# A change to a kernel

A Trainium2 kernel in Tile. Each change is traced through the code before it is run; then its result is given, and at the end why.

## The inputs

From the reference program:

~~~python
D_MODEL = 1024
BATCH = 1
SEQ = 256
DEPTH = 2
PLE_DIM = 256
N_EVEN = (DEPTH + 1) // 2
N_ODD = DEPTH // 2
D_CONV_A = D_MODEL // 2
CONV_A_WIDTH = 3
GDN_HEADS = 4
GDN_DK = D_MODEL // 8
GDN_DV = D_MODEL // 8
GDN_CONV_WIDTH = 4
GDN_CHUNK = 64
DIFF_HEADS = 4
DIFF_DH = D_MODEL // 16
DIFF_QBLK = 128
NUM_BUCKETS = 32
MAX_DISTANCE = 128
D_CONF = D_MODEL // 2
CONF_WIDTH = 31
D_FF = 11 * D_MODEL // 4
N_EXPERTS = 8
TOP_K = 2
D_FF_EXPERT = 7 * D_MODEL // 2
MOE_BLOCK = 256
EPS = 1e-6
EV_WIDTHS = (D_CONV_A, D_CONV_A, D_CONV_A,
             GDN_HEADS * GDN_DK, GDN_HEADS * GDN_DK, GDN_HEADS * GDN_DV,
             GDN_HEADS * GDN_DV, GDN_HEADS, GDN_HEADS)
EV_IN = 3 * D_CONV_A + 2 * GDN_HEADS * GDN_DK + 2 * GDN_HEADS * GDN_DV + 2 * GDN_HEADS
EV_OUT = D_CONV_A + GDN_HEADS * GDN_DV
OD_WIDTHS = (DIFF_HEADS * 2 * DIFF_DH, DIFF_HEADS * 2 * DIFF_DH, DIFF_HEADS * 2 * DIFF_DH, 2 * D_CONF)
OD_IN = 3 * DIFF_HEADS * 2 * DIFF_DH + 2 * D_CONF
~~~

The reference program's inputs, by name, type and shape:

~~~text
x: float32 [1, 256, 1024]
p: float32 [2, 1, 256, 256]
norm_mix_g: float32 [2, 1024]
norm_ffn_g: float32 [2, 1024]
norm_ple_g: float32 [2, 1024]
final_norm_g: float32 [1024]
ev_w_in: float32 [1, 1024, 3592]
ev_conv_a: float32 [1, 3, 512]
ev_gdn_conv: float32 [1, 4, 1536]
ev_gdn_A_log: float32 [1, 4]
ev_gdn_dt_bias: float32 [1, 4]
ev_gdn_norm_g: float32 [1, 128]
ev_w_out: float32 [1, 1024, 1024]
od_w_in: float32 [1, 1024, 2560]
od_lambda: float32 [1, 4, 64]
od_diff_norm_g: float32 [1, 128]
od_conf_dw_w: float32 [1, 31, 512]
od_conf_dw_b: float32 [1, 512]
od_conf_ln_g: float32 [1, 512]
od_conf_ln_b: float32 [1, 512]
od_w_out: float32 [1, 1024, 1024]
rel_bias: float32 [32, 4]
ffn_w_gate_up: float32 [1, 1024, 5632]
ffn_w_down: float32 [1, 2816, 1024]
moe_router: float32 [1, 1024, 8]
moe_w_gate_up: float32 [1, 8, 1024, 7168]
moe_w_down: float32 [1, 8, 3584, 1024]
ple_w_proj: float32 [2, 256, 1024]
ple_w_gate: float32 [2, 1024, 1024]
~~~

## The kernel

This version passes the check below. Parts that the changes do not touch are left out, as marked.

~~~python
import math
from contextlib import ExitStack
import concourse.bass as bass
import concourse.tile as tile
from concourse import mybir
from concourse._compat import with_exitstack
F32 = mybir.dt.float32
F32R = mybir.dt.float32r
I32 = mybir.dt.int32
AF = mybir.ActivationFunctionType
ALU = mybir.AluOpType
AX = mybir.AxisListType
MUL, ADD, SUB, MAX = ALU.mult, ALU.add, ALU.subtract, ALU.max
P = 128
D = 1024
T = 256
NB = 2
KT = D // P
EPS = 1e-6
DFF = 2816
DFE = 3584
NE = 8
LEVELS = (2, 4, 8, 16, 32, 64)
BL = 384
NEG = -1.0e30
LAMBDA_INIT = 0.8 - 0.6 * math.exp(-0.3)
# ... lines 27 to 33 left out
    c0 = c[:, C_L0:]
# ... lines 35 to 43 left out
    oh = np.zeros((33, BL), np.float32)
# ... lines 45 to 53 left out
_COLUMNS = [("norm_mix_g", "mix"), ("norm_ffn_g", "ffn"), ("norm_ple_g", "ple"), ("ev_conv_a", "conva"), ("ev_gdn_conv", "gconv"),
            ("od_conf_dw_w", "dw"), ("od_conf_dw_b", "cb"), ("od_conf_ln_g", "lng"), ("od_conf_ln_b", "lnb")]
_ROWS = ["ev_gdn_dt_bias", "ev_gdn_A_log", "ev_gdn_norm_g", "od_diff_norm_g", "od_lambda", "final_norm_g"]
_SMALL = [n for n, _ in _COLUMNS] + _ROWS
AT = {"mix": 0, "ffn": 16, "ple": 32, "conva": 48, "gconv": 60, "dw": 108, "cb": 232, "lng": 236, "lnb": 240}
N_COL = 244
N_ROW = (4 + 4 + 128, 128 + 256, 1024)
def pack_small(given):
    import numpy as np
    cols = np.concatenate([np.asarray(given[n]).reshape(-1, P) for n, _ in _COLUMNS], 0)
    row = np.concatenate([np.asarray(given[n]).reshape(1, -1) for n in _ROWS], 1)
    return np.ascontiguousarray(cols.T), row
# ... lines 66 to 71 left out
):
    nc = tc.nc
    pe, act, dve, pool, sync = nc.tensor, nc.scalar, nc.vector, nc.gpsimd, nc.sync
    cp = ctx.enter_context(tc.tile_pool(name="cp", bufs=1))
    wr = ctx.enter_context(tc.tile_pool(name="wr", bufs=1))
    gp = ctx.enter_context(tc.tile_pool(name="gp", bufs=1))
    ar = ctx.enter_context(tc.tile_pool(name="ar", bufs=1))
    dr = ctx.enter_context(tc.tile_pool(name="dr", bufs=1, space=bass.MemoryType.DRAM))
    ps = ctx.enter_context(tc.tile_pool(name="ps", bufs=1, space=bass.MemoryType.PSUM))
    def pa(name, shape=(P, 512)):
        return ps.tile(list(shape), F32, tag="a", name=name, bufs=4)
    def s2(name, shape, dt=F32):
        return ar.tile(list(shape), dt, tag="s2", name=name, bufs=S2_BUFS)
    def py(name, shape=(P, 512)):
        return ps.tile(list(shape), F32, tag="y", name=name, bufs=2)
    def pt(name, shape=(P, 512)):
        return ps.tile(list(shape), F32, tag="t", name=name, bufs=2)
    h = cp.tile([P, NB, D], F32, name="h")
    xv = x.rearrange("o (b p) d -> p (o b) d", p=P)
    cst = cp.tile([P, C_L0], F32, name="cst")
    prm = cp.tile([P, N_COL], F32, name="prm")
# ... lines 93 to 96 left out
    ident = cst[:, C_ID : C_ID + P]
    stU = cst[:, C_STU : C_STU + P]
    iota = cst[:, C_IO : C_IO + P]
    iota8 = cst[:, C_IO8 : C_IO8 + NE]
    ones = cp.tile([P, P], F32, name="ones")
    pool.memset(ones, 1.0)
    pool.memset(ar.tile([P, PAD], F32, name="pad"), 0.0)
    def pcol(name, i):
        at = AT[name] + i
        return prm[:, at : at + 1]
    def wsplit(raw, name):
        n, per = raw.shape[1], math.prod(raw.shape[2:])
        step = max(1, min(n, SPL_COLS // per))
        res = []
        for i in range(0, n, step):
            shape = [P, min(step, n - i)] + list(raw.shape[2:])
            wh = wr.tile(shape, F32R, tag="wh", name=f"h_{name}_{i}", bufs=SPL_BUFS)
            wl = wr.tile(shape, F32R, tag="wl", name=f"l_{name}_{i}", bufs=SPL_BUFS)
            last["wcopy"] = act.copy(wh, raw[:, i : i + step])
            last["wsplit"] = dve.tensor_tensor(wl, raw[:, i : i + step], wh.bitcast(F32), SUB)
            res += [(wh[:, j], wl[:, j]) for j in range(shape[1])]
        return res
    early, last = {}, {}
    def after(*names):
        stack = ExitStack()
        for n in names:
            stack.enter_context(tc.issue_after(last[n].ins))
        return stack
    def wraw(view, shape, name, tag=None):
        raw = early.pop(name, None)
        if raw is None:
            if tag:
                raw = gp.tile([P] + list(shape), F32, tag=tag, name=f"r_{name}", bufs=XT_BUFS)
            else:
                raw = wr.tile([P] + list(shape), F32, tag="raw", name=f"r_{name}", bufs=RAW_BUFS)
            sync.dma_start(raw, view)
        return raw
    def wload(view, shape, name, tag=None):
        return wsplit(wraw(view, shape, name, tag), name)
    def mm(o, a, b, start, stop, shared=False):
        last["mm"] = pe.matmul(o, a, b, start=start, stop=stop, skip_group_check=shared)
    def mm3(o, a, b, start, stop, shared=False):
        mm(o, a[0], b[0], start, False, shared)
        mm(o, a[0], b[1], False, False, shared)
        mm(o, a[1], b[0], False, stop, shared)
    def mm3s(triples, start, stop):
        for o, a, b in triples:
            mm(o, a[0], b[0], start, False)
        for o, a, b in triples:
            mm(o, a[1], b[0], False, False)
        for o, a, b in triples:
            mm(o, a[0], b[1], False, stop)
    def parts(shape, tag, name, pool_, bufs=1):
        return (pool_.tile(shape, F32R, tag=tag + "h", name=name + "h", bufs=bufs),
                pool_.tile(shape, F32R, tag=tag + "l", name=name + "l", bufs=bufs))
    def split(dst, src, scale=None):
        if scale is None:
            last["high"] = act.copy(dst[0], src)
            last["split"] = dve.tensor_tensor(dst[1], src, dst[0].bitcast(F32), SUB)
        else:
            last["high"] = act.activation(dst[0], src, AF.Copy, scale=scale)
            last["split"] = dve.scalar_tensor_tensor(dst[1], src, scale, dst[0].bitcast(F32), MUL, SUB)
    def sub2(pr, *idx):
        return pr[0][idx], pr[1][idx]
    uid = [0]
    def rsqrt(v, n):
        uid[0] += 1
        y = gp.tile([P, n], F32, tag=f"rq{n}", name=f"rq{uid[0]}", bufs=2)
        t = gp.tile([P, n], F32, tag=f"rt{n}", name=f"rt{uid[0]}", bufs=2)
        dve.tensor_scalar(t.bitcast(I32), v.bitcast(I32), 1, None, ALU.logical_shift_right)
        dve.tensor_scalar(y.bitcast(I32), t.bitcast(I32), -1, 0x5F3759DF, MUL, ADD)
        for _ in range(3):
            dve.scalar_tensor_tensor(t, y, -0.5, y, MUL, MUL)
            dve.tensor_tensor(t, t, v, MUL)
            last["rsqrt"] = dve.scalar_tensor_tensor(y, t, 1.5, y, ADD, MUL)
        return y
    HALF = (slice(0, 512), slice(512, 1024))
    BLOCKS = [(b, n) for b in range(NB) for n in range(2)]
    PIECES = [(b, c, 512) for c in (0, 512) for b in range(NB)]
    def sum_sq(ss, name, b, i):
        junk = s2(f"jk_{name}{b}{i}", [P, 512])
        act.activation(junk, h[:, b, HALF[i]], AF.Square, accum_out=ss[:, i : i + 1])
    def inv_root(ss, name, n):
        m = gp.tile([P, n], F32, tag=f"ms{n}", name=f"ms_{name}", bufs=2)
        ss = ss.rearrange("q (b i) -> q b i", i=2)
        dve.tensor_tensor(m, ss[:, :, 0], ss[:, :, 1], ADD)
        dve.tensor_scalar(m, m, 1.0 / D, EPS, MUL, ADD)
        return rsqrt(m, n)
    def inv_rms(name, b):
        ss = gp.tile([P, 2], F32, tag="ss", name=f"ss_{name}{b}", bufs=2)
        for i in range(2):
            sum_sq(ss, name, b, i)
        return inv_root(ss, f"{name}{b}", 1)
    def transpose_h(gname, k):
        q = (pt, py)[k // 4](f"nt_{gname}_{k}", (P, 2, T))
        for b in range(NB):
            for j in range(2):
                pe.transpose(q[:, j, b * P : (b + 1) * P], h[:, b, (k + j) * P : (k + j + 1) * P], ident)
        return q
    def gained(xT, gname, k):
        q = transpose_h(gname, k)
        for j in range(2):
            split(sub2(xT, slice(None), k + j), q[:, j, :], scale=pcol(gname[:3], 8 * int(gname[3]) + k + j))
    def late_norm_T(gname):
        xT = parts([P, KT, T], "xT", f"x_{gname}", gp, bufs=XT_BUFS)
        for k in range(0, KT, 2):
            gained(xT, gname, k)
        return xT, [inv_rms(gname, b) for b in range(NB)]
    def halves_norm_T(gname):
        xT = parts([P, KT, T], "xT", f"x_{gname}", gp, bufs=XT_BUFS)
        ss = gp.tile([P, NB * 2], F32, name=f"ss_{gname}")
        def half_done(i):
            for k in (4 * i, 4 * i + 2):
                gained(xT, gname, k)
            last[gname, i, "high"], last[gname, i, "low"] = last["high"], last["split"]
            for b in range(NB):
                sum_sq(ss[:, 2 * b : 2 * b + 2], gname, b, i)
        def roots():
            rr = inv_root(ss, gname, NB)
            return [rr[:, b : b + 1] for b in range(NB)]
        return xT, half_done, roots
    def spread(r, name):
        q = pt(f"sp_{name}", (P, T))
        for b in range(NB):
            mm(q[:, b * P : (b + 1) * P], r[b].to_broadcast([P, P]), ident, True, True)
        rB = gp.tile([P, T], F32, tag="rB", name=f"rB_{name}")
        act.copy(rB, q)
        return rB, rB[:, None, :].to_broadcast([P, 2, T])
    def tview(w, r0, nr, c0, ncol):
        return w[r0 : r0 + nr, c0 : c0 + ncol].rearrange("(k q) c -> q k c", q=P)
    def proj_T(w, c0, xT, name):
        wt = [wload(tview(w, k * P, 4 * P, c0, 512), (4, 512), f"{name}{k}") for k in (0, 4)]
        banks = [pa(f"{name}a", (P, 2, T)), pa(f"{name}b", (P, 2, T))]
        for k in range(KT):
            for c in range(4):
                mm3(banks[c // 2][:, c % 2, :], sub2(wt[k // 4][k % 4], slice(None), slice(c * P, c * P + P)), sub2(xT, slice(None), k),
                    k == 0 and c % 2 == 0, k == KT - 1, True)
        return banks
    def proj_tok(w, c0, xT, name):
        banks = [pa(f"{name}_{b}") for b in range(NB)]
        for k0 in range(0, KT, 4):
            wt = wload(tview(w, k0 * P, 4 * P, c0, 512), (4, 512), f"{name}{k0}")
            for k in range(k0, k0 + 4):
                for b in range(NB):
                    mm3(banks[b], sub2(xT, slice(None), k, slice(b * P, b * P + P)), wt[k - k0], k == 0, k == KT - 1)
        return banks
    def proj4(w, src, name, order, halves=(), pieces=PIECES, pins={}):
        banks = {(b, c): (pa if c % 512 == 0 else py)(f"{name}_{b}{c}", (P, n)) for b, c, n in pieces}
        def add(piece, k, w, c0, start, stop):
            b, c, n = piece
            mm3(banks[b, c], src(k, slice(b * P, b * P + P)), sub2(w, slice(None), slice(c - c0, c - c0 + n)), start, stop)
# ... lines 248 to 262 left out
    def of(xT):
        return lambda k, s: sub2(xT, slice(None), k, s)
    def add_proj(w, src, name, order, scale=None):
        for (b, c), q in sorted(proj4(w, src, name, order).items()):
            s = slice(c, c + 512)
            if scale is None:
                last["h"] = dve.tensor_tensor(h[:, b, s], q, h[:, b, s], ADD)
            else:
                dve.scalar_tensor_tensor(h[:, b, s], q, scale[b], h[:, b, s], MUL, ADD)
    def ple_T(i, bank, mark=""):
        pr = wraw(p[i, 0].rearrange("(b q) c -> q b c", q=P), (NB, 256), f"pr{i}{mark}")
        pT = (s2(f"pTh{i}{mark}", [P, 2, T], F32R), s2(f"pTl{i}{mark}", [P, 2, T], F32R))
        q = bank(f"pp{i}{mark}", (P, 2, T))
        for k in range(2):
            for b in range(NB):
                pe.transpose(q[:, k, b * P : (b + 1) * P], pr[:, b, k * P : (k + 1) * P], ident)
        split(pT, q)
        return pT
    def ple_proj(i, pT, mark=""):
        raw = wraw(tview(ple_w_proj[i], 0, 2 * P, 0, D), (2, D), f"pj{i}{mark}")
# ... lines 283 to 292 left out
        banks, res = {}, [[None, None] for b in range(NB)]
        def product(b, n, bank=pa):
            q = banks[b, n] = bank(f"pj{i}_{b}{n}{mark}")
            for k in range(2):
                mm3(q, sub2(pT, slice(None), k, slice(b * P, b * P + P)), wt[k, n], k == 0, k == 1)
        def copy(b, n):
            res[b][n] = s2(f"pj{i}{b}{n}{mark}", [P, 512])
            act.copy(res[b][n], banks[b, n])
        return product, copy, res
    def ple(i, o, tail=None, mark="", norm=None):
        xT, r = norm or late_norm_T(f"ple{i}{mark}")
        pieces = LAST_PIECES if tail else PIECES
        pins = {2: [(f"ple{i}", 0, "high"), (f"ple{i}", 0, "low")]} if norm else {}
        banks = proj4(ple_w_gate[i], of(xT), f"pg{i}{mark}", (0, 2), (4,), pieces, pins)
        order = pieces if tail else sorted(pieces)
        gate = {}
        def sigmoid(j):
            if j < len(order):
                b, c, n = order[j]
                gate[j] = s2(f"pg{i}{b}{c}{mark}", [P, n])
                last["sigmoid"] = act.activation(gate[j], banks[b, c], AF.Sigmoid, scale=r[b])
# ... lines 314 to 322 left out
    def layer0_mixer():
        with tc.tile_pool(name="l0", bufs=1) as lp:
            W = ev_w_in[0]
            row = lp.tile([P, N_ROW[0]], F32, name="row")
            pool.dma_start(row, row_in[0:1, 0 : N_ROW[0]].to_broadcast([P, N_ROW[0]]))
            cst0 = lp.tile([P, C_N - C_L0], F32, name="cst0")
# ... lines 329 to 332 left out
            def small(name, shape=(P, NB, 4)):
                return lp.tile(list(shape), F32, name=name)
            def pz(n, name):
                return (py, pt)[n](name, (P, 4, P))
            def col4(t):
                return t[:, :, None].to_broadcast([P, 4, P])
# ... lines 339 to 349 left out
            sg = [lp.tile([P, 512], F32, name=f"sg{b}") for b in range(NB)]
# ... lines 351 to 382 left out
            for n in range(NB):
# ... lines 384 to 394 left out
                dve.tensor_tensor(decT[n], pdt, upI[:, None, :].to_broadcast([P, 4, P]), MUL)
            def conv_silu(nm, seg):
                res = []
                for j, bank in enumerate(proj_T(W, 1536 + 512 * seg, xT, f"in_{nm}")):
# ... lines 399 to 407 left out
                return lambda hd, n: res[hd // 2][:, hd % 2, n * P : (n + 1) * P]
            def rows(src, n, name):
                q = pz(n, name)
                for hd in range(4):
                    pe.transpose(q[:, hd, :], src(hd, n), ident)
                return q
            def sums(q, dst, name):
                jk = s2(name, [P, 4, P])
                for hd in range(4):
                    act.activation(jk[:, hd, :], q[:, hd, :], AF.Square, accum_out=dst[:, hd : hd + 1])
# ... lines 418 to 420 left out
            for n in range(NB):
                q = rows(kT, n, f"pkt{n}")
                sums(q, nk[:, n], f"jkk{n}")
                krow.append(lp.tile([P, 4, P], F32, name=f"krow{n}"))
# ... lines 425 to 431 left out
            for n in range(NB):
                Ti.append(lp.tile([P, 4, P], F32, name=f"Ti{n}"))
# ... lines 434 to 436 left out
            for n in range(NB):
# ... lines 438 to 443 left out
                tt = lp.tile([P, 4, 64], F32, tag="Ym", name=f"tt{n}", bufs=2)
# ... lines 445 to 450 left out
                act.copy(U[n], pu)
            def pairs(t, b, half):
                return t.rearrange("q u (m two b) -> q (u m) two b", two=2, b=b)[:, :, half, :]
            for lv, b in enumerate(LEVELS):
                last = lv == len(LEVELS) - 1
                for n in range(NB):
# ... lines 457 to 459 left out
                    Ym = lp.tile([P, 4, 64], F32, tag="Ym", name=f"Ym{b}{n}", bufs=2)
# ... lines 461 to 551 left out
            rs = lp.tile([P, T], F32, name="rs")
# ... lines 553 to 567 left out
    def layer0_ffn():
        with tc.tile_pool(name="ffn", bufs=1) as lp:
            W = ffn_w_gate_up[0]
# ... lines 571 to 582 left out
            for c in range(nt // 2):
                wt = []
                for k in (0, 4):
                    raw = wr.tile([P, 4, 2, 256], F32, tag="raw", name=f"r_gu{c}{k}", bufs=RAW_BUFS)
# ... lines 587 to 602 left out
    def spare(name):
        return ("xTh", "xTl")[SPARE.index(name) % 2] if name in SPARE else None
    def gate_up_view(e, c, k):
        c0, n = CHUNKS[c]
        rows = moe_w_gate_up[0][e][k * P : (k + 1024 // n) * P].rearrange("q (j c) -> q j c", j=2)[:, :, c0 : c0 + n]
        return rows if n == 1024 else rows.rearrange("(t q) j c -> q t j c", q=P)
    def gate_up_shape(c):
        n = CHUNKS[c][1]
        return (2, n) if n == 1024 else (2, 2, n)
    def gate_up_raw(e, c, k):
        name = f"gu{e}_{c}_{k}"
        raw = early.pop(name, None)
# ... lines 615 to 617 left out
        if tag:
            raw = gp.tile([P, *gate_up_shape(c)], F32, tag=tag, name=f"r_{name}", bufs=XT_BUFS)
        else:
            raw = wr.tile([P, *gate_up_shape(c)], F32, tag="raw", name=f"r_{name}", bufs=RAW_BUFS)
        view = gate_up_view(e, c, k)
# ... lines 623 to 628 left out
    def layer1_mixer():
        with tc.tile_pool(name="l1", bufs=1) as lp:
            W = od_w_in[0]
# ... lines 632 to 634 left out
            tb = lp.tile([33, 4], F32, name="tb")
            dve.memset(tb[32:33, :], NEG)
            act.dma_start(tb[0:32, :], rel_bias)
            oh = lp.tile([33, BL], F32, name="oh")
            act.dma_start(oh, oh_in)
            tbp, ohr = parts([33, 4], "tb", "tb", lp), lp.tile([33, BL], F32R, name="ohr")
            split(tbp, tb)
            act.copy(ohr, oh)
            bd = dr.tile([4, P * BL + BL], F32, name="bd")
# ... lines 644 to 655 left out
            row1 = lp.tile([P, N_ROW[1]], F32, name="row1")
            pool.dma_start(row1, row_in[0:1, N_ROW[0] : N_ROW[0] + N_ROW[1]].to_broadcast([P, N_ROW[1]]))
            lv = row1[:, 128:384].rearrange("q (a two c) -> q a two c", a=2, two=2)
            lpr = lp.tile([P, 2, 64], F32, name="lpr")
            dve.tensor_tensor(lpr, lv[:, :, 0, :], lv[:, :, 1, :], MUL)
            le = lp.tile([P, 2], F32, name="le")
            dve.tensor_reduce(le, lpr, AX.X, ADD)
            act.activation(le, le, AF.Exp)
            nlam = lp.tile([P, 1], F32, name="nlam")
            dve.tensor_tensor(nlam, le[:, 1:2], le[:, 0:1], SUB)
            dve.tensor_scalar(nlam, nlam, -LAMBDA_INIT, None, ADD)
            gB = lp.tile([P, P], F32, name="gB1")
            act.mul(gB, row1[:, 0:128], 1.0 - LAMBDA_INIT)
            cg = [lp.tile([P, 2, T], F32, name=f"cg{j}") for j in range(2)]
            cc = [lp.tile([P, 2, T], F32, name=f"cc{j}") for j in range(2)]
# ... lines 671 to 676 left out
            def conformer_conv():
                banks = {}
                for c, first in enumerate(CONV_DVE):
                    for sft in range(first, 31):
                        if sft == first:
                            banks[c] = pa(f"cv{c}", (P, T))
                        if (sft - first) % 4 == 0:
                            dg = lp.tile([P, 4, P], F32, tag="dg", name=f"dg{c}{sft}", bufs=2)
# ... lines 685 to 702 left out
            sso = lp.tile([P, NB, 4], F32, name="sso1")
            for n in range(NB):
                nk = P * (n + 1)
                for hp in (0, 2):
# ... lines 707 to 715 left out
                    nmx = lp.tile([P, 2, 2], F32, tag="nmx", name=f"nmx{n}{hp}", bufs=2)
                    z = lp.tile([P, 2, 2], F32, tag="z", name=f"z{n}{hp}", bufs=2)
# ... lines 718 to 743 left out
            so = lp.tile([P, 8], F32, name="so1")
# ... lines 745 to 767 left out
            var = lp.tile([P, NB], F32, name="var")
# ... lines 769 to 786 left out
    def layer1_moe(pT):
        lp = ctx.enter_context(tc.tile_pool(name="moe", bufs=1))
        wrt = lp.tile([P, KT, NE], F32, name="wrt")
        act.dma_start(wrt, moe_router[0].rearrange("(k q) c -> q k c", q=P))
        product, copy, pj1 = ple_proj(1, pT)
        todo, made = list(BLOCKS), []
        xT = gp.tile([P, KT, T], F32, tag="xTh", name="x_ffn1", bufs=XT_BUFS)
        ss = gp.tile([P, NB * 2], F32, name="ss_ffn1")
# ... lines 795 to 801 left out
                    dve.tensor_scalar(xT[:, k + j, :], q[:, j, :], pcol("ffn", 8 + k + j), None, MUL)
# ... lines 803 to 807 left out
        def some_products(n):
            for _ in range(n):
                made.append(todo.pop(0))
                product(*made[-1])
# ... lines 812 to 816 left out
        WG, WD = moe_w_gate_up[0], moe_w_down[0]
# ... lines 818 to 825 left out
        def sm(name, shape=(P, NB, NE), dt=F32):
            return lp.tile(list(shape), dt, name=name)
        def split_h(b, i):
            split(hsp[b][i], h[:, b, HALF[i]], scale=r[b])
        def top(name, L):
            m, v, vm, o = sm(name + "m", (P, NB, 1)), sm(name + "v"), sm(name + "vm", (P, NB, 1)), sm(name + "o")
            dve.tensor_reduce(m, L, AX.X, MAX)
            dve.tensor_tensor(v, L, m.to_broadcast([P, NB, NE]), ALU.is_equal)
            dve.tensor_tensor(v, v, iota8[:, None, :].to_broadcast([P, NB, NE]), MUL)
            dve.tensor_reduce(vm, v, AX.X, MAX)
            dve.tensor_tensor(o, v, vm.to_broadcast([P, NB, NE]), ALU.is_equal)
            return m, o
        with after("r", "l0"):
            m1, o1 = top("a", pl)
        L = sm("L")
        dve.scalar_tensor_tensor(L, o1, -3.0e38, pl, MUL, ADD)
        m2, o2 = top("b", L)
        Mk = sm("Mk")
        last["Mk"] = dve.tensor_tensor(Mk, o1, o2, ADD)
# ... lines 845 to 849 left out
        mm(pr[:, 1, :], ones, Mk[:, 0, :], True, False)
        mm(pr[:, 1, :], stU, Mk[:, 1, :], False, True)
        pos = sm("pos")
        dve.scalar_tensor_tensor(pos, pr, 1.0, Mk, ADD, MUL)
        with after("mm"):
            some_products(PRODUCTS[2])
        def gather(pair):
            oh = s2(f"oh{pair}", [P, NB, 2, P], F32R)
            for b in range(NB):
                for j in range(2):
                    e = 2 * pair + j
                    last["oh"] = dve.tensor_scalar(oh[:, b, j, :], iota, pos[:, b, e : e + 1], None, ALU.is_equal)
            if pair == 0:
                with after("oh"):
                    for b in range(NB):
                        split_h(b, 1)
                last["h1"], last["l1"] = last["high"], last["split"]
            xe = parts([P, KT, T], "xT", f"xe{pair}", gp, bufs=XT_BUFS)
            for k in range(0, KT, 2):
                q = (py if pair == 0 and k >= 4 else pt)(f"xg{pair}{k}", (P, 2, T))
                for j in range(2):
                    n = 0
                    for b in range(NB):
                        for part in hsp[b][k // 4]:
                            mm(q[:, j, :], part[:, (k % 4 + j) * P : (k % 4 + j + 1) * P], oh[:, b].rearrange("q a c -> q (a c)"), n == 0, n == 3)
                            n += 1
                for j in range(2):
                    split(sub2(xe, slice(None), k + j), q[:, j, :], scale=pcol("ffn", 8 + k + j))
            q = pt(f"oq{pair}", (P, 2, NB, P))
            for j in range(2):
                for b in range(NB):
                    pe.transpose(q[:, j, b, :], oh[:, b, j, :].bitcast(F32), ident)
            ohT = s2(f"ohT{pair}", [P, 2, NB, P], F32R)
            act.copy(ohT, q)
            return xe, ohT
        first = gather(0)
        with after("mm"):
            some_products(PRODUCTS[3])
        with after("h1"):
            for bn in made:
                copy(*bn)
        cnt, G = sm("cnt", (P, 1), I32), sm("G")
        def gates():
            g1, g2, cmx = sm("g1", (P, NB, 1)), sm("g2", (P, NB, 1)), sm("cmx", (P, 1))
            dve.tensor_tensor(g2, m2, m1, SUB)
            dve.tensor_tensor(g2, g2, rr[:, :, None], MUL)
            act.activation(g2, g2, AF.Exp)
            dve.tensor_scalar(g1, g2, 1.0, None, ADD)
            dve.reciprocal(g1, g1)
            dve.tensor_tensor(g2, g2, g1, MUL)
            dve.tensor_tensor(G, o1, g1.to_broadcast([P, NB, NE]), MUL)
            dve.tensor_tensor(o2, o2, g2.to_broadcast([P, NB, NE]), MUL)
            dve.tensor_tensor(G, G, o2, ADD)
            q = pt("cnt", (P, NE))
            for b in range(NB):
                mm(q, ones, Mk[:, b, :], b == 0, b == NB - 1)
            dve.tensor_reduce(cmx, q, AX.X, MAX)
            dve.tensor_copy(cnt, cmx)
        def gate_up_weights(e, c):
            step = 1024 // CHUNKS[c][1]
            for k in range(0, KT, step):
                if (e, c, k) == (0, 0, 0):
                    wt = first_weights
                else:
                    with after("l1", "h1") if (e, c, k) == (0, 0, 1) else ExitStack():
                        wt = wsplit(gate_up_raw(e, c, k), f"{e}_{c}_{k}")
                for t in range(step):
                    for j in range(2):
                        yield k + t, j, wt[j] if step == 1 else sub2(wt[t], slice(None), j)
        def gate_up(e, c, xe, mid):
            ns = CHUNKS[c][1] // 512
            banks = [[pa(f"m{nm}{e}{c}{i}") for i in range(ns)] for nm in "gu"]
            xs = slice((e % 2) * P, (e % 2) * P + P)
            for k, j, wt in gate_up_weights(e, c):
                if (k, j) == (MID, 0):
                    mid()
                mm3s([(banks[j][i], sub2(xe, slice(None), k, xs), sub2(wt, slice(None), slice(i * 512, i * 512 + 512))) for i in range(ns)],
                     k == 0, k == KT - 1)
            def activate():
                res = []
                with after("wcopy", "wsplit"):
                    for i in range(ns):
                        sg = s2(f"msg{e}{c}{i}", [P, 512])
                        act.activation(sg, banks[0][i], AF.Silu)
                        dve.tensor_tensor(sg, banks[1][i], sg, MUL)
                        res.append(sg)
                return res
            return activate
        def h_T(e, c, sgs):
            res = []
            for i, sg in enumerate(sgs):
                q = pt(f"mt{e}{c}{i}", (P, 4, P))
                for g in range(2):
                    for k in range(2):
                        pe.transpose(q[:, 2 * g + k, :], sg[:, 256 * g + k : 256 * g + 256 : 2], ident)
                hT = (s2(f"mhh{e}{c}{i}", [P, 4, P], F32R), s2(f"mhl{e}{c}{i}", [P, 4, P], F32R))
                split(hT, q)
                res += [sub2(hT, slice(None), k) for k in range(4)]
            return res
        def down(e, c, hT, yb, between):
            c0, n = CHUNKS[c]
            res = None
            for g in range(n // 256):
                nm = f"d{e}_{c}_{g}"
                view = WD[e][c0 + g * 256 : c0 + g * 256 + 256].rearrange("(q k) c -> q k c", k=2)
                wt = wload(view, (2, D), nm, spare(nm))
                for i in range(2):
                    mm3s([(yb[half], hT[2 * g + i], sub2(wt[i], slice(None), HALF[half])) for half in range(2)],
                         c == g == i == 0, c == len(CHUNKS) - 1 and g == n // 256 - 1 and i == 1)
                if g == n // 512 - 1 and between:
                    res = between()
            return res
        def combine(e, yb, ohT, half):
            s = slice(half * 512, half * 512 + 512)
            yp = (s2(f"yh{e}{half}", [P, 512], F32R), s2(f"yl{e}{half}", [P, 512], F32R))
            split(yp, yb[half])
            for b in range(NB):
                q = pt(f"cb{e}{half}{b}")
                mm(q, ohT[:, e % 2, b, :], yp[0], True, False)
                mm(q, ohT[:, e % 2, b, :], yp[1], False, True)
                dve.scalar_tensor_tensor(h[:, b, s], q, G[:, b, e : e + 1], h[:, b, s], MUL, ADD)
        yb, xe, hT = {}, {0: first}, {}
        def back(e, c, between=None):
            if c == 0:
                yb[e] = [py(f"y{e}{half}") for half in range(2)]
            if (e, c) == (NE - 1, len(CHUNKS) - 1):
                part = hT.pop((e, c))
                rows = WD[e][CHUNKS[c][0] :].rearrange("(g q k) c -> g q k c", k=2, q=P)
                for half in range(2):
                    raw = wr.tile([P, 4, 512], F32, tag="raw", name=f"r_dl{half}", bufs=RAW_BUFS)
                    for g in range(2):
                        sync.dma_start(raw[:, 2 * g : 2 * g + 2], rows[g][:, :, HALF[half]])
                    wt = wsplit(raw, f"dl{half}")
                    for k in range(4):
                        mm3(yb[e][half], part[k], wt[k], False, k == 3)
                    combine(e, yb[e], xe[e // 2][1], half)
                    last_norm[1](half)
                return
            res = down(e, c, hT.pop((e, c)), yb[e], between)
            if c == len(CHUNKS) - 1:
                for half in range(2):
                    combine(e, yb[e], xe[e // 2][1], half)
            return res
        def more_slots(e, pos):
            oh, ohT = s2(f"voh{e}", [P, NB, P]), s2(f"vot{e}", [P, NB, P])
            for b in range(NB):
                dve.tensor_scalar(oh[:, b, :], iota, pos[:, b, e : e + 1], None, ALU.is_equal)
            xe = gp.tile([P, KT, P], F32, tag="xTl", name=f"vx{e}", bufs=XT_BUFS)
            for k in range(KT):
                q = pt(f"vg{e}{k}")
                n = 0
                for b in range(NB):
                    for part in hsp[b][k // 4]:
                        mm(q[:, :P], part[:, k % 4 * P : (k % 4 + 1) * P].bitcast(F32), oh[:, b], n == 0, n == 3)
                        n += 1
                act.activation(xe[:, k, :], q[:, :P], AF.Copy, scale=pcol("ffn", 8 + k))
            q = pt(f"vq{e}", (P, NB, P))
            for b in range(NB):
                pe.transpose(q[:, b, :], oh[:, b, :], ident)
            act.copy(ohT, q)
            yb = [py(f"vy{e}{half}") for half in range(2)]
            for c in range(7):
                banks = pa(f"vgb{e}{c}"), pa(f"vub{e}{c}")
                for k in range(0, KT, 2):
                    w = gp.tile([P, 2, 2, 512], F32, tag="xTh", name=f"vw{e}{c}{k}", bufs=XT_BUFS)
                    for j in range(2):
                        sync.dma_start(w[:, :, j, :], tview(WG[e], k * P, 2 * P, j * DFE + c * 512, 512))
                    for i in range(2):
                        for j in range(2):
                            mm(banks[j], xe[:, k + i, :], w[:, i, j, :], k + i == 0, k + i == KT - 1)
                sg = s2(f"vs{e}{c}", [P, 512])
                act.activation(sg, banks[0], AF.Silu)
                dve.tensor_tensor(sg, banks[1], sg, MUL)
                q = pt(f"vt{e}{c}", (P, 4, P))
                for i in range(4):
                    pe.transpose(q[:, i, :], sg[:, i * P : (i + 1) * P], ident)
                hT = s2(f"vh{e}{c}", [P, 4, P])
                act.copy(hT, q)
                for k in range(0, 4, 2):
                    w = gp.tile([P, 2, D], F32, tag="xTh", name=f"vd{e}{c}{k}", bufs=XT_BUFS)
                    sync.dma_start(w, tview(WD[e], c * 512 + k * P, 2 * P, 0, D))
                    for i in range(2):
                        for half in range(2):
                            mm(yb[half], hT[:, k + i, :], w[:, i, half * 512 : half * 512 + 512], c == 0 and k + i == 0, c == 6 and k + i == 3)
            for half in range(2):
                s = slice(half * 512, half * 512 + 512)
                y = s2(f"vy{e}{half}", [P, 512])
                act.copy(y, yb[half])
                for b in range(NB):
                    q = pt(f"vc{e}{half}{b}")
                    mm(q, ohT[:, b, :], y, True, True)
                    dve.scalar_tensor_tensor(h[:, b, s], q, G[:, b, e : e + 1], h[:, b, s], MUL, ADD)
        def overflow():
            over = nc.values_load(cnt[0:1, 0:1], min_val=0, max_val=T)
            def more():
                pos2 = lp.tile([P, NB, NE], F32, name="pos2")
                dve.tensor_scalar(pos2, pos, -float(P), None, ADD)
                for e in range(NE):
                    more_slots(e, pos2)
            return over > P, more
        prev = None
        for e in range(NE):
            for c in range(len(CHUNKS)):
                if e % 2 == 1 and c == 2 and e < NE - 1:
                    xe[e // 2 + 1] = gather(e // 2 + 1)
                def mid():
                    if prev:
                        hT[prev] = h_T(*prev, sg)
                    if (e, c) == (0, LATE):
                        for bn in todo:
                            product(*bn, pt)
                            copy(*bn)
                activate = gate_up(e, c, xe[e // 2][0], mid)
                if prev:
                    sg = back(*prev, activate)
                else:
                    sg = activate()
# ... lines 1067 to 1072 left out
        return pj1, (last_norm[0], last_norm[2]()), overflow
    def finish(src):
        ov = out.rearrange("o (b p) d -> p (o b) d", p=P)
        for b in range(NB):
            sync.dma_start(ov[:, b, :], src[:, b, :])
# ... lines 1078 to 1099 left out
    def last_part(pj, mark="", norm=None):
        fin = gp.tile([P, 4 * len(LAST_PIECES)], F32, tag="fin", name=f"fin{mark}")
# ... lines 1102 to 1132 left out
    over, more = overflow()
    with tc.If(over):
        more()
        product, copy, pj1 = ple_proj(1, ple_T(1, pt, "v"), "v")
# ... lines 1137 to 1140 left out
LAST_PIECES = ((0, 0, 512), (0, 512, 512), (1, 0, 512), (1, 512, 256), (1, 768, 256))
RAW_BUFS = 11
PAD = 8
CONV_DVE = (31, 31, 5, 9)
MID = 1
X_DVE = (3, 7)
PRODUCTS = (0, 2, 1, 0)
LATE = 1
CHUNKS = ((0, 1024), (1024, 1024), (2048, 1024), (3072, 512))
SPARE = ("gu0_0_0", "gu0_0_1", "d0_0_1", "d0_0_3", "d0_1_1", "d0_1_3", "d0_2_1", "d0_2_3", "d0_3_1", "d1_0_1", "d1_0_3")
S2_BUFS = 12
SPL_BUFS = 4
SPL_COLS = 1024
XT_BUFS = 2
_INS = ['x', 'p', 'ev_w_in', 'ev_w_out', 'od_w_in', 'od_w_out', 'rel_bias', 'ffn_w_gate_up', 'ffn_w_down', 'moe_router',
        'moe_w_gate_up', 'moe_w_down', 'ple_w_proj', 'ple_w_gate']
_OUTS = [((1, 256, 1024), 'float32')]
def kernel(**inputs):
# ... lines 1159 to 1168 left out
    for name, a in given.items():
        arrays[f"in_{name}_dram"] = a
        args.append(nc.dram_tensor(f"in_{name}_dram", a.shape, _mybir.dt.from_np(a.dtype), kind="ExternalInput").ap())
    for i, (shape, dtype) in enumerate(_OUTS):
        dt = _mybir.dt.from_np(_np.dtype(dtype))
        args.append(nc.dram_tensor(f"out_{i}_dram", shape, dt, kind="ExternalOutput").ap())
# ... lines 1175 to 1180 left out
~~~

## The check

Each version is built for the chip and then run in the instruction-level simulator with its race detector on. The run must end, and the outputs must be finite and agree with the reference within bounds. A version can fail by a data race, a semaphore race, a deadlock, NaN or inf, wrong values, a read of memory that it has not written, or a refusal by the build. The simulator fills memory that was never written with NaN and refuses most reads of bytes that still belong to an earlier tile. Tile gives a tile its slot at its first write; tiles of one tag take their slots in the order in which the code first writes them, while other ready work may be reordered; a deadlock over slots is found when the kernel is built.

## Change 1, to the kernel above

~~~diff
--- before.py
+++ after.py
@@ -602,9 +602,17 @@
             return pj0
     def spare(name):
         return ("xTh", "xTl")[SPARE.index(name) % 2] if name in SPARE else None
+    ids = {}
+    def expert(w, e):
+        if e == 0:
+            return w[0][0]
+        if e not in regs:
+            regs[e] = nc.values_load(ids["t"][0:1, e - 1 : e], engines=[mybir.EngineType.SP], min_val=1, max_val=NE - 1)
+        return w[0][bass.ds(regs[e], 1)].rearrange("o r c -> (o r) c")
+    regs = {}
     def gate_up_view(e, c, k):
         c0, n = CHUNKS[c]
-        rows = moe_w_gate_up[0][e][k * P : (k + 1024 // n) * P].rearrange("q (j c) -> q j c", j=2)[:, :, c0 : c0 + n]
+        rows = expert(moe_w_gate_up, e)[k * P : (k + 1024 // n) * P].rearrange("q (j c) -> q j c", j=2)[:, :, c0 : c0 + n]
         return rows if n == 1024 else rows.rearrange("(t q) j c -> q t j c", q=P)
     def gate_up_shape(c):
         n = CHUNKS[c][1]
@@ -851,20 +859,46 @@
         mm(pr[:, 1, :], stU, Mk[:, 1, :], False, True)
         pos = sm("pos")
         dve.scalar_tensor_tensor(pos, pr, 1.0, Mk, ADD, MUL)
+        NO = NE - 1
+        pn = pt("cnt", (P, NE))
+        for b in range(NB):
+            mm(pn, ones, Mk[:, b, :], b == 0, b == NB - 1)
         with after("mm"):
             some_products(PRODUCTS[2])
+        key, cmp, rank, Pm = sm("key", (P, NE)), sm("cmp", (P, NO, NO)), sm("rank", (P, NO)), sm("Pm", (P, NO, NO))
+        tmp, posr = sm("tmp", (P, NB, NO, NO)), sm("posr")
+        dve.scalar_tensor_tensor(key, pn, float(NE), iota8, MUL, ADD)
+        dve.tensor_tensor(cmp, key[:, None, 1:].to_broadcast([P, NO, NO]), key[:, 1:, None].to_broadcast([P, NO, NO]), ALU.is_ge)
+        dve.tensor_reduce(rank, cmp, AX.X, ADD)
+        dve.tensor_tensor(Pm, rank[:, None, :].to_broadcast([P, NO, NO]), iota[:, :NO, None].to_broadcast([P, NO, NO]), ALU.is_equal)
+        def ranked(dst, src):
+            for b in range(NB):
+                dve.tensor_tensor(tmp[:, b], src[:, b, None, 1:].to_broadcast([P, NO, NO]), Pm, MUL)
+            dve.tensor_reduce(dst[:, :, 1:], tmp, AX.X, ADD)
+            dve.tensor_copy(dst[:, :, 0:1], src[:, :, 0:1])
+        ranked(posr, pos)
+        def order():
+            idf, ids["t"] = sm("idf", (P, NO)), sm("ids", (P, NO), I32)
+            dve.tensor_tensor(cmp, Pm, iota8[:, None, 1:].to_broadcast([P, NO, NO]), MUL)
+            dve.tensor_reduce(idf, cmp, AX.X, ADD)
+            dve.tensor_scalar(idf, idf, -1.0, float(NE), MUL, ADD)
+            dve.tensor_copy(ids["t"], idf)
+        def few(e):
+            return e >= FEW
         def gather(pair):
-            oh = s2(f"oh{pair}", [P, NB, 2, P], F32R)
+            small = few(2 * pair)
+            n_e, n_s = (4, P // 2) if small else (2, P)
+            oh = s2(f"oh{pair}", [P, NB, n_e, n_s], F32R)
             for b in range(NB):
-                for j in range(2):
+                for j in range(n_e):
                     e = 2 * pair + j
-                    last["oh"] = dve.tensor_scalar(oh[:, b, j, :], iota, pos[:, b, e : e + 1], None, ALU.is_equal)
+                    last["oh"] = dve.tensor_scalar(oh[:, b, j, :], iota[:, :n_s], posr[:, b, e : e + 1], None, ALU.is_equal)
             if pair == 0:
                 with after("oh"):
                     for b in range(NB):
                         split_h(b, 1)
                 last["h1"], last["l1"] = last["high"], last["split"]
-            xe = parts([P, KT, T], "xT", f"xe{pair}", gp, bufs=XT_BUFS)
+            xe = parts([P, KT // 2, n_e, 2, n_s] if small else [P, KT, T], "xT", f"xe{pair}", gp, bufs=XT_BUFS)
             for k in range(0, KT, 2):
                 q = (py if pair == 0 and k >= 4 else pt)(f"xg{pair}{k}", (P, 2, T))
                 for j in range(2):
@@ -874,21 +908,47 @@
                             mm(q[:, j, :], part[:, (k % 4 + j) * P : (k % 4 + j + 1) * P], oh[:, b].rearrange("q a c -> q (a c)"), n == 0, n == 3)
                             n += 1
                 for j in range(2):
-                    split(sub2(xe, slice(None), k + j), q[:, j, :], scale=pcol("ffn", 8 + k + j))
-            q = pt(f"oq{pair}", (P, 2, NB, P))
-            for j in range(2):
-                for b in range(NB):
-                    pe.transpose(q[:, j, b, :], oh[:, b, j, :].bitcast(F32), ident)
-            ohT = s2(f"ohT{pair}", [P, 2, NB, P], F32R)
-            act.copy(ohT, q)
-            return xe, ohT
-        first = gather(0)
+                    dst, src = sub2(xe, slice(None), k + j) if not small else None, q[:, j, :]
+                    if small:
+                        x4 = xe[(k + j) // 4][:, (k + j) % 4]
+                        dst, src = (x4[:, :, 0], x4[:, :, 1]), src.rearrange("q (e s) -> q e s", e=n_e)
+                    split(dst, src, scale=pcol("ffn", 8 + k + j))
+            for j in range(n_e):
+                s = slice(j * n_s, j * n_s + n_s)
+                if small:
+                    tokens[2 * pair + j] = [xe[k // 4][:, k % 4, j].rearrange("q i s -> q (i s)") for k in range(KT)]
+                else:
+                    tokens[2 * pair + j] = [sub2(xe, slice(None), k, s) for k in range(KT)]
+            def spread_slots():
+                ohT = []
+                for j0 in range(0, n_e, 2):
+                    one = oh.bitcast(F32)[:, :, j0 : j0 + 2]
+                    if small:
+                        twice = s2(f"ot{pair}{j0}", [P, NB, 2, 2, n_s])
+                        for b in range(NB):
+                            act.copy(twice[:, b], one[:, b, :, None, :].to_broadcast([P, 2, 2, n_s]))
+                        one = twice.rearrange("q b e i s -> q b e (i s)")
+                    q = pt(f"oq{pair}{j0}", (P, 2, NB, P))
+                    for j in range(2):
+                        for b in range(NB):
+                            pe.transpose(q[:, j, b, :], one[:, b, j, :], ident)
+                    t = s2(f"ohT{pair}{j0}", [P, 2, NB, P], F32R)
+                    act.copy(t, q)
+                    ohT += [t[:, 0], t[:, 1]]
+                for j in range(n_e):
+                    slots[2 * pair + j] = ohT[j]
+            if small:
+                return spread_slots
+            spread_slots()
+        slots, tokens = {}, {}
+        gather(0)
+        order()
         with after("mm"):
             some_products(PRODUCTS[3])
         with after("h1"):
             for bn in made:
                 copy(*bn)
-        cnt, G = sm("cnt", (P, 1), I32), sm("G")
+        cnt, G, Gr, cap = sm("cnt", (P, 1), I32), sm("G"), sm("Gr"), sm("cap", (P, NE))
         def gates():
             g1, g2, cmx = sm("g1", (P, NB, 1)), sm("g2", (P, NB, 1)), sm("cmx", (P, 1))
             dve.tensor_tensor(g2, m2, m1, SUB)
@@ -900,10 +960,12 @@
             dve.tensor_tensor(G, o1, g1.to_broadcast([P, NB, NE]), MUL)
             dve.tensor_tensor(o2, o2, g2.to_broadcast([P, NB, NE]), MUL)
             dve.tensor_tensor(G, G, o2, ADD)
-            q = pt("cnt", (P, NE))
-            for b in range(NB):
-                mm(q, ones, Mk[:, b, :], b == 0, b == NB - 1)
-            dve.tensor_reduce(cmx, q, AX.X, MAX)
+            ranked(Gr, G)
+            dve.tensor_scalar(cap[:, 1:], rank, FEW - 0.5, P / 2.0, ALU.is_gt, MUL)
+            dve.memset(cap[:, 0:1], 0.0)
+            dve.tensor_tensor(key, key, iota8, SUB)
+            dve.scalar_tensor_tensor(key, key, 1.0 / NE, cap, MUL, ADD)
+            dve.tensor_reduce(cmx, key, AX.X, MAX)
             dve.tensor_copy(cnt, cmx)
         def gate_up_weights(e, c):
             step = 1024 // CHUNKS[c][1]
@@ -916,19 +978,29 @@
                 for t in range(step):
                     for j in range(2):
                         yield k + t, j, wt[j] if step == 1 else sub2(wt[t], slice(None), j)
-        def gate_up(e, c, xe, mid):
+        def products(e, triples, start, stop):
+            if not few(e):
+                return mm3s(triples, start, stop)
+            for part in range(2):
+                for o, a, b in triples:
+                    mm(o, a, b[part], start and part == 0, stop and part == 1)
+        def gate_up(e, c, mid):
             ns = CHUNKS[c][1] // 512
             banks = [[pa(f"m{nm}{e}{c}{i}") for i in range(ns)] for nm in "gu"]
-            xs = slice((e % 2) * P, (e % 2) * P + P)
             for k, j, wt in gate_up_weights(e, c):
                 if (k, j) == (MID, 0):
                     mid()
-                mm3s([(banks[j][i], sub2(xe, slice(None), k, xs), sub2(wt, slice(None), slice(i * 512, i * 512 + 512))) for i in range(ns)],
-                     k == 0, k == KT - 1)
+                products(e, [(banks[j][i], tokens[e][k], sub2(wt, slice(None), slice(i * 512, i * 512 + 512))) for i in range(ns)],
+                         k == 0, k == KT - 1)
             def activate():
                 res = []
                 with after("wcopy", "wsplit"):
                     for i in range(ns):
+                        if few(e):
+                            res.append([s2(f"ms{nm}{e}{c}{i}", [P, 512]) for nm in "gu"])
+                            for j in range(2):
+                                act.copy(res[i][j], banks[j][i])
+                            continue
                         sg = s2(f"msg{e}{c}{i}", [P, 512])
                         act.activation(sg, banks[0][i], AF.Silu)
                         dve.tensor_tensor(sg, banks[1][i], sg, MUL)
@@ -938,6 +1010,19 @@
         def h_T(e, c, sgs):
             res = []
             for i, sg in enumerate(sgs):
+                if few(e):
+                    q = pt(f"mt{e}{c}{i}", (P, 2, 4, P // 2))
+                    for j in range(2):
+                        for g in range(2):
+                            for k in range(2):
+                                mm(q[:, j, 2 * g + k, :], sg[j][:, 256 * g + k : 256 * g + 256 : 2], both, True, True)
+                    t = s2(f"mgu{e}{c}{i}", [P, 4, P // 2])
+                    act.activation(t, q[:, 0], AF.Silu)
+                    dve.tensor_tensor(t, q[:, 1], t, MUL)
+                    hT = s2(f"mh{e}{c}{i}", [P, 4, 2, P // 2], F32R)
+                    split((hT[:, :, 0], hT[:, :, 1]), t)
+                    res += [hT[:, k].rearrange("q i s -> q (i s)") for k in range(4)]
+                    continue
                 q = pt(f"mt{e}{c}{i}", (P, 4, P))
                 for g in range(2):
                     for k in range(2):
@@ -951,44 +1036,46 @@
             res = None
             for g in range(n // 256):
                 nm = f"d{e}_{c}_{g}"
-                view = WD[e][c0 + g * 256 : c0 + g * 256 + 256].rearrange("(q k) c -> q k c", k=2)
+                view = expert(moe_w_down, e)[c0 + g * 256 : c0 + g * 256 + 256].rearrange("(q k) c -> q k c", k=2)
                 wt = wload(view, (2, D), nm, spare(nm))
                 for i in range(2):
-                    mm3s([(yb[half], hT[2 * g + i], sub2(wt[i], slice(None), HALF[half])) for half in range(2)],
-                         c == g == i == 0, c == len(CHUNKS) - 1 and g == n // 256 - 1 and i == 1)
+                    products(e, [(yb[half], hT[2 * g + i], sub2(wt[i], slice(None), HALF[half])) for half in range(2)],
+                             c == g == i == 0, c == len(CHUNKS) - 1 and g == n // 256 - 1 and i == 1)
                 if g == n // 512 - 1 and between:
                     res = between()
             return res
-        def combine(e, yb, ohT, half):
+        def combine(e, yb, half):
             s = slice(half * 512, half * 512 + 512)
             yp = (s2(f"yh{e}{half}", [P, 512], F32R), s2(f"yl{e}{half}", [P, 512], F32R))
             split(yp, yb[half])
             for b in range(NB):
                 q = pt(f"cb{e}{half}{b}")
-                mm(q, ohT[:, e % 2, b, :], yp[0], True, False)
-                mm(q, ohT[:, e % 2, b, :], yp[1], False, True)
-                dve.scalar_tensor_tensor(h[:, b, s], q, G[:, b, e : e + 1], h[:, b, s], MUL, ADD)
-        yb, xe, hT = {}, {0: first}, {}
+                mm(q, slots[e][:, b, :], yp[0], True, False)
+                mm(q, slots[e][:, b, :], yp[1], False, True)
+                dve.scalar_tensor_tensor(h[:, b, s], q, Gr[:, b, e : e + 1], h[:, b, s], MUL, ADD)
+        yb, hT = {}, {}
+        both = sm("both", (P, P // 2))
+        dve.tensor_tensor(both, ident[:, : P // 2], ident[:, P // 2 :], ADD)
         def back(e, c, between=None):
             if c == 0:
                 yb[e] = [py(f"y{e}{half}") for half in range(2)]
             if (e, c) == (NE - 1, len(CHUNKS) - 1):
                 part = hT.pop((e, c))
-                rows = WD[e][CHUNKS[c][0] :].rearrange("(g q k) c -> g q k c", k=2, q=P)
+                rows = expert(moe_w_down, e)[CHUNKS[c][0] :].rearrange("(g q k) c -> g q k c", k=2, q=P)
                 for half in range(2):
                     raw = wr.tile([P, 4, 512], F32, tag="raw", name=f"r_dl{half}", bufs=RAW_BUFS)
                     for g in range(2):
                         sync.dma_start(raw[:, 2 * g : 2 * g + 2], rows[g][:, :, HALF[half]])
                     wt = wsplit(raw, f"dl{half}")
                     for k in range(4):
-                        mm3(yb[e][half], part[k], wt[k], False, k == 3)
-                    combine(e, yb[e], xe[e // 2][1], half)
+                        products(e, [(yb[e][half], part[k], wt[k])], False, k == 3)
+                    combine(e, yb[e], half)
                     last_norm[1](half)
                 return
             res = down(e, c, hT.pop((e, c)), yb[e], between)
             if c == len(CHUNKS) - 1:
                 for half in range(2):
-                    combine(e, yb[e], xe[e // 2][1], half)
+                    combine(e, yb[e], half)
             return res
         def more_slots(e, pos):
             oh, ohT = s2(f"voh{e}", [P, NB, P]), s2(f"vot{e}", [P, NB, P])
@@ -1040,18 +1127,20 @@
                     mm(q, ohT[:, b, :], y, True, True)
                     dve.scalar_tensor_tensor(h[:, b, s], q, G[:, b, e : e + 1], h[:, b, s], MUL, ADD)
         def overflow():
-            over = nc.values_load(cnt[0:1, 0:1], min_val=0, max_val=T)
+            over = nc.values_load(cnt[0:1, 0:1], min_val=0, max_val=T + P // 2)
             def more():
                 pos2 = lp.tile([P, NB, NE], F32, name="pos2")
-                dve.tensor_scalar(pos2, pos, -float(P), None, ADD)
+                dve.scalar_tensor_tensor(pos2, pos, -float(P), cap[:, None, :].to_broadcast([P, NB, NE]), ADD, ADD)
                 for e in range(NE):
                     more_slots(e, pos2)
             return over > P, more
         prev = None
         for e in range(NE):
             for c in range(len(CHUNKS)):
-                if e % 2 == 1 and c == 2 and e < NE - 1:
-                    xe[e // 2 + 1] = gather(e // 2 + 1)
+                if e % 2 == 1 and c == 2 and e <= FEW - 1:
+                    spread_slots = gather(e // 2 + 1)
+                if (e, c) == (FEW, 1):
+                    spread_slots()
                 def mid():
                     if prev:
                         hT[prev] = h_T(*prev, sg)
@@ -1059,7 +1148,7 @@
                         for bn in todo:
                             product(*bn, pt)
                             copy(*bn)
-                activate = gate_up(e, c, xe[e // 2][0], mid)
+                activate = gate_up(e, c, mid)
                 if prev:
                     sg = back(*prev, activate)
                 else:
@@ -1143,6 +1232,7 @@
 PAD = 8
 CONV_DVE = (31, 31, 5, 9)
 MID = 1
+FEW = 4
 X_DVE = (3, 7)
 PRODUCTS = (0, 2, 1, 0)
 LATE = 1
~~~

### Trace

1. Hunks in order.
   - `expert`/`ids`/`regs`: expert index for weight DMAs becomes an SP register loaded from `ids["t"]` [P,7] I32.
   - Routing: `pn` (PSUM tag t), `key`, `cmp`, `rank`, `Pm`, `tmp`, `posr`; functions `ranked`, `order`, `few`.
   - `gather`: pair 2 takes four experts of 64 slots; `tokens`, `slots`, `spread_slots` replace the returned pair.
   - `gates`: `Gr`, `cap`, and a count taken from `key`.
   - `products`, `gate_up`, `activate`, `h_T`, `down`, `combine`, `both`: path for positions ≥ 4 with high and low halves stacked in one stationary operand.
   - `overflow`: new bound and `cap`. Main loop: gathers at (1,2) and (3,2), `spread_slots()` at (4,1). `FEW = 4`.

2. Is the ranking a permutation? `top` multiplies matches by `iota8` and takes a maximum, so its entries are positive and distinct. `order` computes `-idf + 8`, which returns e if `iota8` = 8-e; the constants are left out, but that form is the one giving ties to the lower index. `key = 8*count + iota8` is then unique. `cmp[r,e'] = key[e'] >= key[r]` includes itself, so ranks are 1..7. `iota` must start at 1, since `pos` is `(pr+1)*Mk` and unrouted tokens hold 0. `Pm[r,e]` therefore has one 1 per row, and `ids` lies in 1..7, inside `min_val=1, max_val=NE-1`.

3. Ranked tables: `tmp[:, b]` is [P,7,7], the source row broadcast over r; reducing the last axis of [P,2,7,7] gives [P,2,7], matching `dst[:, :, 1:]`. Column 0 is filled by the copy. Every byte of `posr` and `Gr` is written before `gather` and `combine` can read it, provided the `gates` call, which is not printed, stays ahead of the first combine as `G` already required.

4. Are register loads ordered? `order()` follows `gather(0)` and precedes any printed request with e ≥ 1. The e = 0 branch returns `w[0][0]`, so early loads of expert 0 need no `ids`. The prefetch list itself is unseen. `idf` needs only `Pm` and `iota8`, so SP waiting on it does not wait on later weights. The `ds` slice is [1, r, c], rearranged to [r, c], on an HBM source; largest byte offset is 7·1024·7168·4, about 205 MB.

5. PSUM: `pn` needs a t slot of two. `pr` is read by `pos` before, and `pl`'s printed readers precede `pn`; its only later reader is `key`. The (P,2,4,64) tile is 512 fp32, exactly 2 KiB. Its sixteen `both` matmuls are each a complete group with start and stop. A later start clears bits, not data, as the Trainium skill's PSUM page states, and no finished group accumulates again.

6. Gather small: `xe` is [P,4,4,2,64], 2048 elements, equal to [P,8,256], so the xT slots keep their size. For k+j = 5, `xe[1][:,1]` is [P,4,2,64]; destinations are [P,4,64] with high in index 0 and low in 1. Source `q[:, j, :]` is [P,256] viewed as [4,64]. Index k 0..3 fills the first tile and 4..7 the second; `tokens` reads the same indices, [P,128] contiguous. Nothing is unwritten.

7. Arithmetic of few: stationary columns 0–63 are xh, 64–127 xl. Two matmuls with wh and wl give all four products. `both[p,s]` is 1 for p = s and p = s+64, so `h_T` sums the two halves while transposing, giving gate and up for 64 slots. SiLU and product follow the sum, as they must. `hT` again stacks high and low; `yb` rows 0–63 and 64–127 are partial sums. `twice` duplicates the one-hot, so `combine` adds both row halves into each token. The DVE product takes one PSUM input, `q[:, 1]`.

8. Do s2's twelve slots deadlock? Four hold `pj1` through the loop; where `hsp` lives is unseen, though eight such tiles beside these four would have filled s2 already.
   - (4,0): pj 4, ohT1 1, oh2 1, hT of (3,3) 2, four new `ms`: 12. `combine(3)` then has hT released and takes yh, yl: 12.
   - (4,1): ohT1 is gone after that combine. pj 4, oh2 1, ms 4 = 9; twice 10, ohT 11; first twice released; second twice 11, second ohT 12. Then oh2 and twice go: 10.
   - `h_T` i = 0: mgu, mh reach 10; its gate and up copies are released by the matmuls before `mgu`. i = 1 fits.
   - Middle few chunk: pj 4, ohT 2, mh 2, next `ms` 4 = 12.
   - End of a few expert: pj 4, ohT 2, ms 4, yh/yl 2 = 12, after mh is done.
   The count is exact but never 13, and each release stands earlier in program order than the next write.

9. xT slots: the last spare in that list, `d1_0_3`, is requested by `back(1,0)` during (1,1), before `gather(1)` at (1,2). `gather(2)` at (3,2) takes the slot of xe0, whose last readers were expert 1's gate_up. Fewer generations than before remain.

10. Loop names: `spread_slots` is None after (1,2), then the function after (3,2), called at (4,1). `slots[4]` is first read by `combine(4)` during (5,0). `tokens[4..7]` exist before (4,0). The last chunk (7,3) has ns = 1 and four hT entries, matching `part[k]`.

11. Overflow: `cap` is 64 where rank > 3.5, the same experts at positions 4..7. `(key-iota8)/8 + cap` exceeds 128 exactly when a capped expert has over 64 tokens or another over 128. `pos2 = pos - 128 + cap` starts the remainder at 1; unrouted tokens become -128 or -64, matching no `iota`. The fourth largest count is at most 128, so 128 extra slots suffice. It uses unranked `G`, `WG`, `WD`, consistently. The maximum 256+64 covers the count.

12. Space: new `sm` tiles are about 1.3 KiB per partition; the total cannot be formed from printed lines. `key` is altered in `gates` only after `cmp` and `rank` consumed it.

13. No fault emerged. The riskiest access is the s2 peak of twelve at (4,1), closed by `twice` being freed by its transposes before the second ohT. Residual risk lies in the dynamic DRAM slice, SBUF room and unseen lines. The forecast is a pass.

Verdict before the run: it passes the check (chance of passing: 77 in 100).

### Result

The version passed the check. It also gave the right result on a Trainium2 chip.

## Why change 1 passed

A near version deadlocked:

~~~text
DeadlockException: Deadlock detected!
Tile yl30_10123 (needed by I-10125, InstTensorTensor from kernel.py::155) is waiting for a slot of tag 's2' of pool 'ar' (bufs=12); all of that tag's slots are held by msg400_10092, msg401_10096, msu400_10093, msu401_10097, ohT10_7199, ohT20_9396, ohT22_9406, pj100_5562, pj101_5564, pj110_5566, pj111_5831, yh30_10122.
Tile h_d4_0_2_0_10372 (needed by I-10374, InstTensorCopy from kernel.py::115) is waiting for a slot of tag 'wh' of pool 'wr' (bufs=4); all of that tag's slots are held by h_d4_0_0_0_10328, h_d4_0_0_1_10332, h_d4_0_1_0_10346, h_d4_0_1_1_10350.
[cut]
~~~

From that version to this one:

~~~diff
--- before.py
+++ after.py
@@ -914,21 +914,5 @@
                         dst, src = (x4[:, :, 0], x4[:, :, 1]), src.rearrange("q (e s) -> q e s", e=n_e)
                     split(dst, src, scale=pcol("ffn", 8 + k + j))
-            ohT = []
-            for j0 in range(0, n_e, 2):
-                one = oh.bitcast(F32)[:, :, j0 : j0 + 2]
-                if small:
-                    twice = s2(f"ot{pair}{j0}", [P, NB, 2, 2, n_s])
-                    for b in range(NB):
-                        act.copy(twice[:, b], one[:, b, :, None, :].to_broadcast([P, 2, 2, n_s]))
-                    one = twice.rearrange("q b e i s -> q b e (i s)")
-                q = pt(f"oq{pair}{j0}", (P, 2, NB, P))
-                for j in range(2):
-                    for b in range(NB):
-                        pe.transpose(q[:, j, b, :], one[:, b, j, :], ident)
-                t = s2(f"ohT{pair}{j0}", [P, 2, NB, P], F32R)
-                act.copy(t, q)
-                ohT += [t[:, 0], t[:, 1]]
             for j in range(n_e):
-                slots[2 * pair + j] = ohT[j]
                 s = slice(j * n_s, j * n_s + n_s)
                 if small:
@@ -936,4 +920,25 @@
                 else:
                     tokens[2 * pair + j] = [sub2(xe, slice(None), k, s) for k in range(KT)]
+            def spread_slots():
+                ohT = []
+                for j0 in range(0, n_e, 2):
+                    one = oh.bitcast(F32)[:, :, j0 : j0 + 2]
+                    if small:
+                        twice = s2(f"ot{pair}{j0}", [P, NB, 2, 2, n_s])
+                        for b in range(NB):
+                            act.copy(twice[:, b], one[:, b, :, None, :].to_broadcast([P, 2, 2, n_s]))
+                        one = twice.rearrange("q b e i s -> q b e (i s)")
+                    q = pt(f"oq{pair}{j0}", (P, 2, NB, P))
+                    for j in range(2):
+                        for b in range(NB):
+                            pe.transpose(q[:, j, b, :], one[:, b, j, :], ident)
+                    t = s2(f"ohT{pair}{j0}", [P, 2, NB, P], F32R)
+                    act.copy(t, q)
+                    ohT += [t[:, 0], t[:, 1]]
+                for j in range(n_e):
+                    slots[2 * pair + j] = ohT[j]
+            if small:
+                return spread_slots
+            spread_slots()
         slots, tokens = {}, {}
         gather(0)
@@ -1134,5 +1139,7 @@
             for c in range(len(CHUNKS)):
                 if e % 2 == 1 and c == 2 and e <= FEW - 1:
-                    gather(e // 2 + 1)
+                    spread_slots = gather(e // 2 + 1)
+                if (e, c) == (FEW, 1):
+                    spread_slots()
                 def mid():
                     if prev:
~~~

The tight place is `combine` for expert 3 while position 4 starts. `back(3, 3, activate)` runs `activate()` for (4,0) first, and that holds four s2 tiles (`s2(f"ms{nm}{e}{c}{i}", [P, 512])`). Then `combine` needs `yh30` and `yl30` together.

The near version built the transposed one-hots inside `gather(2)`, at (3,2). Its message lists twelve holders: four `pj`, `ohT10`, `ohT20`, `ohT22`, four `ms`, `yh30`; `yl30` is the thirteenth. `yh30` cannot be freed before the subtraction in `split` that reads it and writes `yl30`, and `ohT10` is freed only after the `combine` matmuls, which need `yl30` first.

The freeing of the `ms` tiles by `h_T` is likely blocked too: its `pt` tile comes after the `cb3..` tiles in code order, and those wait for `yl30`. The second message fits likewise: expert 4's `down` weights fill `wh`, likely because `yb[4]` needs y banks that `combine(3)` still reads.

Here `gather(2)` returns `spread_slots` without calling it, and `if (e, c) == (FEW, 1): spread_slots()` comes after that combine. One tile, `oh2`, stands in for `ohT20` and `ohT22`: 4+1+1+4+2 = 12. At (4,1) `ohT10` is gone, and the count does not pass 12. The rule that tiles of one tag are first written in code order is stated under the check; the twelve slots come from `S2_BUFS = 12` and the message.

The trace in hindsight. The forecast was right. Step 8 decided it: its (4,0) line, "takes yh, yl: 12", is the count that the near version misses by one. It does not say that the deferral makes that count fit, and step 13 names (4,1) as the peak instead. Step 8's 12 at the second ohT of (4,1) is too high: `act.copy(t, q)` first writes that tile after the transposes have read the second `twice` and the copies have read `oh2`, so both can be free by then.

Step 5 is false in "Its sixteen `both` matmuls": one (P,2,4,64) tile takes 2·2·2 = 8, and sixteen only over both tiles of a 1024-wide chunk.

Step 2 assumed the values of `iota` and `iota8` from left-out lines. Step 8's doubt about `hsp` is settled for that moment: no `hsp` tile is among the twelve holders. The result also settles the doubts on the dynamic DRAM slice and SBUF room.

To carry over. When a change enlarges what one stage keeps in a shared slot tag, recount the live tiles at the point where the previous stage's last consumer still needs its own, and check whether tiles prepared early for a later stage can be written after it.
